# A change to a kernel

A Trainium2 kernel in raw Bass. Each change is traced through the code before it is run; then its result is given, and at the end why.

## The inputs

From the reference program:

~~~python
D_MODEL = 1024
BATCH = 1
SEQ = 1024
DEPTH = 1
PLE_DIM = 256
EPS = 1e-6
N_HEADS = 8
QK_NOPE = 64
QK_ROPE = 32
QK_HEAD = QK_NOPE + QK_ROPE
V_HEAD = 64
Q_LORA = 256
KV_LORA = 128
ROPE_THETA = 10000.0
Q_BLOCK = 128
ATTN_WIDTH = N_HEADS * V_HEAD
POOL_WINDOWS = (2, 4, 8, 16)
POOL_GROUPS = 4
POOL_WIDTH = 512
POOL_GROUP_DIM = POOL_WIDTH // POOL_GROUPS
N_EXPERTS = 32
TOP_K = 4
D_EXPERT = 1024
SWIGLU_ALPHA = 1.702
SWIGLU_LIMIT = 7.0
EXPERT_BLOCK = 128
IN_SPLITS = (Q_LORA, Q_LORA + KV_LORA, Q_LORA + KV_LORA + QK_ROPE,
             Q_LORA + KV_LORA + QK_ROPE + POOL_WIDTH)
IN_PROJ_WIDTH = Q_LORA + KV_LORA + QK_ROPE + POOL_WIDTH + 2 * D_MODEL
kernel_name = "hybrid_mla_pool_moe_ple_block"
~~~

The reference program's inputs, by name, type and shape:

~~~text
x: float32 [1, 1024, 1024]
p: float32 [1, 1, 1024, 256]
positions: int32 [1, 1024]
g_mix: float32 [1, 1024]
w_in: float32 [1, 1024, 2976]
g_q_lat: float32 [1, 256]
w_q_b: float32 [1, 256, 768]
g_kv_lat: float32 [1, 128]
w_kv_b: float32 [1, 128, 1024]
g_q_head: float32 [1, 96]
g_k_nope: float32 [1, 64]
g_k_rope: float32 [1, 32]
w_pool: float32 [1, 4, 128, 128]
pool_scale: float32 [1, 512]
w_attn_out: float32 [1, 512, 1024]
w_pool_out: float32 [1, 512, 1024]
w_o: float32 [1, 1024, 1024]
g_ffn: float32 [1, 1024]
w_router: float32 [1, 1024, 32]
b_router: float32 [1, 32]
w_gate_up: float32 [1, 32, 1024, 2048]
b_gate_up: float32 [1, 32, 2048]
w_down: float32 [1, 32, 1024, 1024]
b_down: float32 [1, 32, 1024]
g_ple: float32 [1, 1024]
w_ple_gate: float32 [1, 1024, 1024]
w_ple: float32 [1, 256, 1024]
~~~

## The kernel

This version passes the check below. Parts that the changes do not touch are left out, as marked.

~~~python
from contextlib import ExitStack
import numpy as np
import concourse.bass as bass
from concourse import mybir
ALU = mybir.AluOpType
ACT = mybir.ActivationFunctionType
AX = mybir.AxisListType
F32 = mybir.dt.float32
BF16 = mybir.dt.bfloat16
I32 = mybir.dt.int32
U32 = mybir.dt.uint32
P = 128
# ... lines 13 to 16 left out
TOP_K = 4
POOL_WINDOWS = (2, 4, 8, 16)
NEG = -1e30
BANK = 512
# ... lines 21 to 24 left out
def ahead_loop(eng, tiles, ready, begin, finish):
    def tile(n, b):
        begin(n, b)
        ready(n + 1, 1 - b)
        finish(n, b)
    ready(0, 0)
    tile(0, 0)
    with eng.Fori(0, tiles // 2 - 1) as i:
        tile(2 * i + 1, 1)
        tile(2 * i + 2, 0)
    begin(tiles - 1, 1)
    finish(tiles - 1, 1)
def nothing(n, b):
    pass
def pair_loop(eng, tiles, body, first=0):
    with eng.Fori(first // 2, tiles // 2) as i:
        for b in (0, 1):
            body(2 * i + b, b)
def view(arena, start, *dims):
    flat = arena[:, start:start + int(np.prod(dims))]
    if len(dims) == 1:
        return flat
    names = "abc"[:len(dims)]
    return flat.rearrange(
        f"p ({' '.join(names)}) -> p {' '.join(names)}", **{n: d for n, d in zip(names, dims)})
def build(nc, x, p, positions, g_mix, w_in, g_q_lat, w_q_b, g_kv_lat, w_kv_b, g_q_head, g_k_nope,
          g_k_rope, w_pool, pool_scale, w_attn_out, w_pool_out, w_o, g_ffn, w_router, b_router,
          w_gate_up, b_gate_up, w_down, b_down, g_ple, w_ple_gate, w_ple, out):
    S, D = x.shape[1:]
    T = S // P
    K = D // P
# ... lines 56 to 60 left out
    V = w_kv_b.shape[2] // H - NOPE
# ... lines 62 to 66 left out
    E = w_router.shape[2]
    FF = w_down.shape[2]
    KF = FF // P
    PLE = p.shape[3]
    KP = PLE // P
# ... lines 72 to 76 left out
    x2d, out2d = x[0], out[0]
    w_in, w_q_b, w_kv_b, w_attn_out, w_pool_out, w_o = (
        a[0] for a in (w_in, w_q_b, w_kv_b, w_attn_out, w_pool_out, w_o))
    w_gate_up, w_down, w_ple_gate, w_ple, p2d = w_gate_up[0], w_down[0], w_ple_gate[0], w_ple[0], p[0, 0]
    x1_dram = nc.dram_tensor("x1_rows", [S, D], F32).ap()
# ... lines 82 to 85 left out
    with ExitStack() as top:
        def sb(name, shape, dt=F32, ctx=top):
            return ctx.enter_context(nc.sbuf_tensor(name, shape, dt))
        arena_w = sb("arena_w", [P, 3 * 8192])
        arena_h = sb("arena_h", [P, 8192])
        arena_m = sb("arena_m", [P, 8192])
        arena_a = sb("arena_a", [P, 8192])
        ident = sb("ident", [P, P])
        gain_row = sb("gain_row", [P, D])
# ... lines 95 to 97 left out
        dest_all = sb("dest_all", [P, T, TOP_K], I32)
        gates_all = sb("gates_all", [P, T, TOP_K])
# ... lines 100 to 102 left out
        banks = [top.enter_context(nc.psum_tensor(f"bank{i}", [P, BANK], F32)) for i in range(8)]
        always = top.enter_context(nc.semaphore("always"))
        def wait_value(eng, sem, value):
            if not isinstance(value, int):
                value = eng.to_reg(value)
                eng.wait_ge(always, 1)
            eng.wait_ge(sem, value)
# ... lines 110 to 128 left out
            def sem(n):
                if n not in sems:
                    sems[n] = ctx.enter_context(nc.semaphore(f"{name}_{n}"))
                return sems[n]
# ... lines 133 to 135 left out
        def front():
            ctx, sem = stage("front")
            PAD = POOL_WINDOWS[-1]
            with ctx:
# ... lines 140 to 189 left out
                with nc.Block() as block:
# ... lines 191 to 197 left out
                        sp.dma_start(xt[1], x2d[P:2 * P, :]).then_inc(sem("x1"), 16)
# ... lines 199 to 222 left out
                                           base=0, pattern=[[-1, P]], channel_multiplier=1).then_inc(sem("ident"), 1)
# ... lines 224 to 276 left out
                        def turn(n):
                            pe.wait_ge(sem("xn_ready"), n + 1)
                            if n >= 2:
                                pe.wait_ge(sem("latT"), n - 1)
                            if n >= 3:
                                pe.wait_ge(sem("mixed"), n - 2)
                            for k in range(K):
                                t = pe.transpose((TP0, TP1)[k // 4][:, (k % 4) * P:(k % 4 + 1) * P],
                                                 xt[n % 2][:, k * P:(k + 1) * P], ident[:, :])
                            t.then_inc(sem("xT_psum"), 1)
# ... lines 287 to 343 left out
                        pe.wait_ge(sem("ident"), 1)
# ... lines 345 to 399 left out
                        def scale(n):
                            b = n % 2
                            act.wait_ge(sem(f"x{b}"), 16 * (n // 2 + 1))
                            act.activation(junk_x, xt[b], ACT.Square, scale=float(D) ** -0.5, accum_out=ms[b]).then_inc(sem("a_ms"), 1)
                            act.wait_ge(sem("a_ms"), n + 1)
                            act.activation(rms[b], ms[b], ACT.Sqrt, bias=eps[:, :]).then_inc(sem("rms"), 1)
                        def turn(n):
                            act.wait_ge(sem("xT_psum"), n + 1)
                            act.activation(hT[:, 0:4, columns(n)], TP0[:, :].rearrange("p (k t) -> p k t", t=P), ACT.Copy).then_inc(sem("hT_act"), 1)
# ... lines 409 to 482 left out
                        def gate(n, j, order):
                            act.wait_ge(sem("gates_psum"), order)
                            act.activation(gate_first[n][j], GATES[n][j][:, :], ACT.Sigmoid)
# ... lines 486 to 492 left out
                    def _(dve):
# ... lines 494 to 528 left out
                        def scale(n):
                            b = n % 2
                            dve.wait_ge(sem("rms"), n + 1)
                            dve.reciprocal(rstd[b], rms[b]).then_inc(sem("v_rstd"), 1)
                            if n == 0:
                                dve.wait_ge(sem("gain"), 16)
                            dve.wait_ge(sem("v_rstd"), n + 1)
                            dve.scalar_tensor_tensor(xt[b], xt[b], rstd[b], gain_row[:, :], ALU.mult, ALU.mult).then_inc(sem("xn_ready"), 1)
                        def turn(n):
                            dve.wait_ge(sem("xT_psum"), n + 1)
                            dve.tensor_copy(hT[:, 4:8, columns(n)], TP1[:, :].rearrange("p (k t) -> p k t", t=P)).then_inc(sem("hT_dve"), 1)
# ... lines 540 to 574 left out
                        def windows(n):
# ... lines 576 to 590 left out
                            for g, window in enumerate(POOL_WINDOWS):
                                first = PAD + (window if n == 0 else 0)
# ... lines 593 to 625 left out
        def attend():
            ctx, sem = stage("att")
            with ctx:
# ... lines 629 to 638 left out
                SCALE = float(1.0 / np.sqrt(HD))
                score = [banks[0:2], banks[2:4]]
                turn = banks[4:6]
                obank = banks[6:8]
                AHEAD = 2
                with nc.Block() as block:
                    @block.sync
                    def _(sp):
# ... lines 647 to 649 left out
                    def _(pool):
# ... lines 651 to 679 left out
                    def _(pe):
# ... lines 681 to 688 left out
                        def scores(h, b, s):
# ... lines 690 to 694 left out
                            for j in range(0, width, BANK):
                                w = min(BANK, width - j)
                                last = j + w == width
                                m = pe.matmul(score[s % 2][j // BANK][:, 0:w], qTh[b][0:HD, s * P:(s + 1) * P], kTh[b][0:HD, j:j + w],
                                              start=True, stop=not last, skip_group_check=True)
                            m = pe.matmul(score[s % 2][s // 4][:, w - P:w], identb[:, :], maskb[:, :], start=False, stop=True,
                                          skip_group_check=True)
# ... lines 702 to 746 left out
                    def _(act):
# ... lines 748 to 751 left out
                        def exps(h, s):
# ... lines 753 to 755 left out
                            pair = score[s % 2]
                            if two:
                                act.activation(prob[s % 2][:, 0:BANK], pair[0][:, :], ACT.Exp, bias=negmax[s % 2], scale=SCALE,
                                               accum_out=total[s % 2])
                                act.activation(prob[s % 2][:, BANK:(s + 1) * P], pair[1][:, 0:(s - 3) * P], ACT.Exp, bias=negmax[s % 2],
                                               scale=SCALE, accum_out=total2[s % 2]).then_inc(sem("exps"), 1)
                            else:
                                act.activation(prob[s % 2][:, 0:n1], pair[0][:, 0:n1], ACT.Exp, bias=negmax[s % 2], scale=SCALE,
                                               accum_out=total[s % 2]).then_inc(sem("exps"), 1)
# ... lines 765 to 780 left out
                        def keep_out(h, b, pair, half):
                            wait_value(act, sem("o_psum"), 2 * h + (half + 1))
                            rows = attnT[b * V:(b + 1) * V, bass.ds(pair, 1), :].rearrange("p o s -> p (o s)")
# ... lines 784 to 796 left out
                    def _(dve):
# ... lines 798 to 800 left out
                        def maxes(h, s):
                            wait_value(dve, sem("scores"), T * h + (s + 1))
                            pair = score[s % 2]
# ... lines 804 to 838 left out
        def merge():
            ctx, sem = stage("merge")
            with ctx:
                WB = 8192
# ... lines 843 to 846 left out
                sig = [[view(arena_w, WB + 6144 + 512 * (2 * n + j), BANK) for j in (0, 1)] for n in (0, 1)]
                prod = [[view(arena_w, WB + 8192 + 512 * (2 * n + j), BANK) for j in (0, 1)] for n in (0, 1)]
                with nc.Block() as block:
                    @block.sync
                    def _(sp):
# ... lines 852 to 855 left out
                        def load(c, b):
                            s = sem(f"w{b}")
                            sp.dma_start(wga[b], w_in[:, columns(GATE_A, c)].rearrange("(k p) n -> p k n", p=P)).then_inc(s, 16)
                            sp.dma_start(wgp[b], w_in[:, columns(GATE_P, c)].rearrange("(k p) n -> p k n", p=P)).then_inc(s, 16)
                            sp.dma_start(wya[b], w_attn_out[:, columns(0, c)].rearrange("(k p) n -> p k n", p=P)).then_inc(s, 16)
                            sp.dma_start(wyp[b], w_pool_out[:, columns(0, c)].rearrange("(k p) n -> p k n", p=P)).then_inc(s, 16)
# ... lines 862 to 869 left out
                    def _(pe):
                        def column(c, b):
                            wait_value(pe, sem(f"w{b}"), 32 * c + 32 * b)
                            for n in (0, 1):
                                ga, gp, ya, yp = banks[4 * n:4 * n + 4]
                                half = slice(n * BANK, (n + 1) * BANK)
# ... lines 876 to 894 left out
                    def _(act):
# ... lines 896 to 900 left out
                                    act.activation(sig[n][j], banks[4 * n + j][:, :], ACT.Sigmoid).then_inc(sem("sig"), 1)
# ... lines 902 to 906 left out
                    def _(dve):
# ... lines 908 to 913 left out
                                wait_value(dve, sem("sig"), 4 * c + (2 * n - 2))
# ... lines 915 to 924 left out
                    def _(pool):
# ... lines 926 to 931 left out
        def route():
            ctx, sem = stage("route")
            with ctx:
                w_out = view(arena_w, 0, K, D)
                xt = [view(arena_a, D * b, D) for b in (0, 1)]
                x1 = [view(arena_a, D * (2 + b), D) for b in (0, 1)]
                h2 = [view(arena_a, D * (4 + b), D) for b in (0, 1)]
                junk = view(arena_a, D * 6, D)
# ... lines 940 to 945 left out
                part = view(arena_h, 5130, 1)
                ms, rms, rstd = (view(arena_h, 5132 + j, 1) for j in range(3))
# ... lines 948 to 956 left out
                dst = [view(arena_h, 5576 + 4 * b, TOP_K).bitcast(I32) for b in (0, 1)]
# ... lines 958 to 970 left out
                key, cls, oh, first, shift_e, nit = (view(arena_a, 7840 + E * j, E) for j in range(6))
# ... lines 972 to 980 left out
                TB0, TB1, LG, RK = banks[4:8]
                with nc.Block() as block:
                    @block.sync
                    def _(sp):
# ... lines 985 to 991 left out
                        def store(n, b):
                            wait_value(sp, sem("h2_ready"), n + 1)
                            sp.dma_start(x1_dram[bass.ds(n * P, P), :], x1[b]).then_inc(sem("stored"), 16)
                            sp.dma_start(h2_dram[bass.ds(n * P, P), :], h2[b]).then_inc(sem("stored"), 16)
                            wait_value(sp, sem("stored"), 32 * n + 32)
                            sp.sem_inc(sem("rows_free"), 1)
                        sp.sem_inc(sem("rows_free"), 2)
# ... lines 999 to 1011 left out
                    def _(pool):
# ... lines 1013 to 1027 left out
                            wait_value(pool, sem("dst"), n + 1)
# ... lines 1029 to 1044 left out
                        pool.wait_ge(sem("stored"), 32 * T)
# ... lines 1046 to 1048 left out
                    def _(pe):
# ... lines 1050 to 1064 left out
                        def turn(n, b):
                            wait_value(pe, sem("h2_ready"), n + 1)
                            for k in range(K):
                                m = pe.transpose((TB0, TB1)[k // 4][:, (k % 4) * P:(k % 4 + 1) * P], h2[b][:, k * P:(k + 1) * P], ident[:, :])
                            m.then_inc(sem("h2T_psum"), 1)
# ... lines 1070 to 1088 left out
                    def _(act):
                        def norm(n, b):
                            wait_value(act, sem("x1_sum"), n + 1)
                            act.activation(junk, x1[b], ACT.Square, scale=float(D) ** -0.5, accum_out=ms).then_inc(sem("ms"), 1)
                            wait_value(act, sem("ms"), n + 1)
                            act.activation(rms, ms, ACT.Sqrt, bias=eps[:, :]).then_inc(sem("rms"), 1)
                        def keep(n, b):
                            wait_value(act, sem("h2T_psum"), n + 1)
                            act.activation(h2T[b][:, 0:4, :].rearrange("p k t -> p (k t)"), TB0[:, :], ACT.Copy).then_inc(sem("h2T"), 1)
# ... lines 1098 to 1111 left out
                    def _(dve):
# ... lines 1113 to 1123 left out
                        def norm(n, b):
                            wait_value(dve, sem("x1_psum"), n + 1)
                            wait_value(dve, sem(f"x{b}"), 8 * n + (16 - 8 * b))
                            wait_value(dve, sem("rows_free"), n + 1)
                            for j in (0, 1):
                                half = slice(j * BANK, (j + 1) * BANK)
                                m = dve.tensor_tensor(x1[b][:, half], banks[2 * b + j][:, :], xt[b][:, half], ALU.add)
                            m.then_inc(sem("x1_sum"), 1)
                            wait_value(dve, sem("rms"), n + 1)
                            dve.reciprocal(rstd, rms).then_inc(sem("rstd"), 1)
                            wait_value(dve, sem("rstd"), n + 1)
                            dve.scalar_tensor_tensor(h2[b], x1[b], rstd, gain_row[:, :], ALU.mult, ALU.mult).then_inc(sem("h2_ready"), 1)
# ... lines 1136 to 1160 left out
                            dve.tensor_copy(dst[b], destf).then_inc(sem("dst"), 1)
# ... lines 1162 to 1219 left out
        CT = CW // P
# ... lines 1221 to 1224 left out
        w_gu_here = [top.enter_context(nc.semaphore(f"w_gu{c}")) for c in range(CH)]
        w_dn_here = top.enter_context(nc.semaphore("w_dn"))
        def load_gate_up(eng, e, c):
            for w, at in ((wg, c * CW), (wu, FF + c * CW)):
                eng.dma_start(w[c], w_gate_up[bass.ds(e, 1)][:, :, at:at + CW].rearrange("o (k p) n -> p (o k) n", p=P)).then_inc(w_gu_here[c], 16)
        def load_down(eng, e):
            eng.dma_start(wd, w_down[bass.ds(e, 1)].rearrange("o (k p) n -> p (o k) n", p=P)).then_inc(w_dn_here, 16)
        REST = WIDTH - P
        xg = view(arena_a, 0, D)
        QUARTERS = P // REST
        QW = D // QUARTERS
        xq = view(arena_a, D, QW)
        idx_a = view(arena_m, 11 * WIDTH + 32, 1).bitcast(I32)
        idx_b = view(arena_m, 11 * WIDTH + 33, 1).bitcast(I32)
        idx_q = view(arena_m, 11 * WIDTH + 34, 1).bitcast(I32)
        rows_listed, rows_here, rows_split = (top.enter_context(nc.semaphore(n)) for n in ("rows_listed", "rows_here", "rows_split"))
        h2_quarters = h2_dram.rearrange("s (q w) -> (s q) w", w=QW)
        def gather_rows(pool, slot, i):
            pool.dma_start(idx_a, list_dram[bass.ds(slot, P), :]).then_inc(rows_listed, 16)
            for q in range(QUARTERS):
                pool.dma_start(idx_b[q * REST:(q + 1) * REST, :], list_dram[bass.ds(slot + P, REST), :]).then_inc(rows_listed, 16)
            wait_value(pool, rows_listed, 80 * i + 80)
            pool.tensor_scalar(idx_q, idx_b, float(QUARTERS), quarter[:, :], ALU.mult, ALU.add).then_inc(rows_split, 1)
            pool.indirect_dma_start(xg, None, h2_dram, bass.IndirectOffsetOnAxis(idx_a, 0)).then_inc(rows_here, 16)
# ... lines 1249 to 1254 stand in the diff
                y_a = view(arena_a, 2 * D, D)
                y_b = view(arena_a, 3 * D, 2, P)
                xT = view(arena_a, 4 * D, K, WIDTH)
                actT = view(arena_a, 4 * D + K * WIDTH, KF, WIDTH)
                gc, sg, gs = ([view(arena_m, WIDTH * (2 * j + b), WIDTH) for b in (0, 1)] for j in range(3))
                uc = [view(arena_m, WIDTH * (8 + j), WIDTH) for j in range(3)]
                bias = view(arena_m, 11 * WIDTH, 3 * K)
                yT = view(arena_m, 12 * WIDTH, K, P)
# ... lines 1263 to 1268 stand in the diff
                def n_items(eng):
                    return field(eng, 0, 2 + len(WIDTHS), E, E + S * TOP_K // WIDTH)
                with nc.Block() as block:
                    @block.sync
                    def _(sp):
                        def load(i):
                            e = field(sp, i, 0, 0, E - 1)
                            for c in range(CH):
                                wait_value(sp, sem("gu_psum"), KF * i + (CT * c + CT - KF))
                                load_gate_up(sp, e, c)
                            wait_value(sp, sem("dn_psum"), K * i)
# ... lines 1280 to 1290 stand in the diff
                        with pool.Fori(0, n) as i:
                            wait_value(pool, sem("x_psum"), 2 * i + 2)
                            gather_rows(pool, field(pool, i + 1, 1, 0, SLOTS - P), i + 1)
                    @block.tensor
                    def _(pe):
                        def turn_x(i, rest):
                            wait_value(pe, rows_here, 32 * i + 32)
                            if not isinstance(i, int):
                                wait_value(pe, sem("y_kept"), 3 * i)
                            if rest:
                                for h in (0, 1):
                                    pe.transpose(x_rest[:, h * P:(h + 1) * P], xq[:, h * P:(h + 1) * P], ident[:, :])
                            for j, bank in enumerate(x_bank):
                                for h in range(4):
                                    d = 4 * j + h
                                    m = pe.transpose(bank[:, h * P:(h + 1) * P], xg[:, d * P:(d + 1) * P], ident[:, :])
                                m.then_inc(sem("x_psum"), 1)
                        def gate_up(i, width):
                            wait_value(pe, sem("xT_act"), 2 * i + 2)
                            wait_value(pe, sem("xT_dve"), i + 1)
                            for f in range(KF):
                                c, at = f // CT, (f % CT) * P
                                if f % CT == 0:
                                    wait_value(pe, w_gu_here[c], 32 * i + 32)
                                if f >= 3:
                                    wait_value(pe, sem("gu_read"), KF * i + (f - 2))
# ... lines 1317 to 1323 left out
                        def down(i, width):
                            def part(d, k):
# ... lines 1326 to 1334 left out
                            part(0, KF - 1).then_inc(sem("dn_psum"), 1)
# ... lines 1336 to 1340 left out
                            for d in range(2, K):
                                wait_value(pe, sem("yT"), K * i + d)
                                for k in range(KF):
                                    m = part(d, k)
# ... lines 1345 to 1347 left out
                                if d == 4:
                                    wait_value(pe, sem("xT_act"), 2 * i + 4)
                                turn_y(K * i + d, d - 1, width > P)
                        def turn_y(before, d, rest):
                            wait_value(pe, sem("yT"), before + 1)
                            at = slice((d % 4) * P, (d % 4 + 1) * P)
                            if rest and d % 4 == 3:
                                h = d // 4
                                pe.transpose(YB[:, h * P:(h + 1) * P], yR[:, 4 * h:4 * h + 4, :].rearrange("p k t -> p (k t)"), ident[:, :])
                            pe.transpose(YA[:, at], yT[:, d, :], ident[:, :]).then_inc(sem("y_psum"), 1)
                        def item(i, width):
                            gate_up(i, width)
                            turn_x(i + 1, width > P)
                            down(i, width)
                        bounds = [field(pe, 0, 3 + j, j + 1, E + S * TOP_K // WIDTH) for j in range(len(WIDTHS))]
                        n = bounds[-1]
                        turn_x(0, True)
                        for first, end, width in zip([0] + bounds[:-1], bounds, WIDTHS):
# ... lines 1366 to 1371 stand in the diff
                            wait_value(act, sem("x_psum"), 2 * i + 1)
                            act.activation(xT[:, 0:4, 0:P], TX[:, :].rearrange("p (k t) -> p k t", t=P), ACT.Copy).then_inc(sem("xT_act"), 1)
                            act.activation(xT[:, :, P:WIDTH].rearrange("p (j h) r -> p h j r", h=2),
                                           x_rest[:, 0:2 * P].rearrange("p (h j r) -> p h j r", h=2, r=REST), ACT.Copy).then_inc(sem("xT_act"), 1)
                        n = n_items(act)
                        act.sem_inc(sem("stored"), 48)
                        act.sem_inc(sem("y_kept"), 3)
                        keep_x(0)
                        with act.Fori(0, n) as i:
                            for f in range(KF):
                                wait_value(act, sem("gc"), KF * i + (f + 1))
                                act.activation(sg[f % 2], gc[f % 2], ACT.Sigmoid, scale=SWIGLU_ALPHA).then_inc(sem("sg"), 1)
                            keep_x(i + 1)
                            wait_value(act, sem("stored"), 48 * i + 48)
                            for half in (0, 1):
                                wait_value(act, sem("y_psum"), K * i + (4 * half + 5))
                                at = slice(half * BANK, (half + 1) * BANK)
                                act.activation(y_a[:, at], YA[:, :], ACT.Copy).then_inc(sem("y_kept"), 1)
                            act.activation(y_b.rearrange("p h c -> p (h c)"), YB[:, 0:2 * P], ACT.Copy).then_inc(sem("y_kept"), 1)
                            row = field(act, i, 2, 0, ROWS)
                            wait_value(act, sem("y_kept"), 3 * i + 6)
                            act.dma_start(y_dram[bass.ds(row, P), :], y_a).then_inc(sem("stored"), 16)
                            for h in (0, 1):
                                to = y_dram[bass.ds(row + P, REST), h * BANK:(h + 1) * BANK]
                                act.dma_start(to.rearrange("r (j c) -> j r c", c=P), y_b[:, h, :]).then_inc(sem("stored"), 16)
                        wait_value(act, sem("stored"), 48 * n + 48)
                    @block.vector
                    def _(dve):
# ... lines 1400 to 1406 left out
                        with dve.Fori(0, n) as i:
                            e = field(dve, i, 0, 0, E - 1)
                            dve.tensor_copy(bias[:, 0:KF], bias_gu[:, bass.ds(e * (2 * KF), KF)])
                            dve.tensor_scalar(bias[:, KF:2 * KF], bias_gu[:, bass.ds(e * (2 * KF) + KF, KF)], 1.0, None, ALU.add)
                            dve.tensor_copy(bias[:, 2 * KF:2 * KF + K], bias_dn[:, bass.ds(e * K, K)]).then_inc(sem("bias"), 1)
                            wait_value(dve, sem("bias"), i + 1)
                            def swiglu(f):
                                wait_value(dve, sem("sg"), KF * i + (f + 1))
                                dve.tensor_tensor(gs[f % 2], gc[f % 2], sg[f % 2], ALU.mult).then_inc(sem("gs"), 1)
                                wait_value(dve, sem("gs"), KF * i + (f + 1))
                                dve.scalar_tensor_tensor(actT[:, f, :], uc[f % 3], 1.0 - SWIGLU_LIMIT, gs[f % 2], ALU.max, ALU.mult).then_inc(sem("act"), 1)
                            for f in range(KF):
                                wait_value(dve, sem("gu_psum"), KF * i + (f + 1))
                                bank = GU[f % 3]
                                dve.tensor_scalar(gc[f % 2], bank[:, 0:WIDTH], bias[:, f:f + 1], SWIGLU_LIMIT, ALU.add, ALU.min).then_inc(sem("gc"), 1)
                                dve.tensor_scalar(uc[f % 3], bank[:, WIDTH:2 * WIDTH], bias[:, KF + f:KF + f + 1], 1.0 + SWIGLU_LIMIT,
                                                  ALU.add, ALU.min).then_inc(sem("gu_read"), 1)
                                if f:
                                    swiglu(f - 1)
                            swiglu(KF - 1)
                            keep_x(i + 1)
                            for d in range(K):
                                wait_value(dve, sem("dn_psum"), K * i + (d + 1))
                                if d == 0:
                                    wait_value(dve, sem("y_psum"), K * i + 1)
                                dve.tensor_scalar(yR[:, d, :], DN[d % 2][:, P:WIDTH], bias[:, 2 * KF + d:2 * KF + d + 1], None, ALU.add)
# ... lines 1433 to 1575 stand in the diff
        route()
        experts()
        combine()
INS = ["x", "p", "positions", "g_mix", "w_in", "g_q_lat", "w_q_b", "g_kv_lat", "w_kv_b", "g_q_head",
       "g_k_nope", "g_k_rope", "w_pool", "pool_scale", "w_attn_out", "w_pool_out", "w_o", "g_ffn",
       "w_router", "b_router", "w_gate_up", "b_gate_up", "w_down", "b_down", "g_ple", "w_ple_gate", "w_ple"]
def kernel(**inputs):
# ... lines 1583 to 1595 left out
~~~

## The check

Each version is built for the chip and then run in the instruction-level simulator with its race detector on. The run must end, and the outputs must be finite and agree with the reference within bounds. A version can fail by a data race, a semaphore race, a deadlock, NaN or inf, wrong values, a read of memory that it has not written, or a refusal by the build. The simulator fills memory that was never written with NaN and refuses most reads of bytes that still belong to an earlier tile.

## Change 1, to the kernel above

~~~diff
--- before.py
+++ after.py
@@ -1249,6 +1249,17 @@
             wait_value(pool, rows_split, i + 1)
             pool.indirect_dma_start(xq, None, h2_quarters, bass.IndirectOffsetOnAxis(idx_q, 0)).then_inc(rows_here, 16)
             wait_value(pool, rows_here, 32 * i + 32)
+        w_emb = view(arena_m, 4096, KP, D)
+        p_rows = view(arena_m, 6144, T, PLE)
+        pT = view(arena_w, 22 * D, KP, S)
+        emb = view(arena_a, 0, T, D)
+        emb_made, emb_kept = (top.enter_context(nc.semaphore(n)) for n in ("emb_made", "emb_kept"))
+        def embed(pe, n, pair):
+            for j, bank in enumerate(pair):
+                for k in range(KP):
+                    m = pe.matmul(bank[:, :], pT[:, k, n * P:(n + 1) * P], w_emb[:, k, j * BANK:(j + 1) * BANK],
+                                  start=(k == 0), stop=(k == KP - 1))
+            m.then_inc(emb_made, 1)
         def experts():
             ctx, sem = stage("ex")
             with ctx:
@@ -1263,6 +1274,7 @@
                 yR = view(arena_m, 12 * WIDTH + K * P, K, REST)
                 GU, TX, DN, YA, YB = banks[0:3], banks[3], banks[4:6], banks[6], banks[7]
                 x_rest, x_bank = YB, (TX, YA)
+                p_bank = (TX, GU[2], DN[0], DN[1])
                 def field(eng, i, f, lo, hi):
                     where = i * ITEM_FIELDS + f
                     return eng.value_load(items[0:1, bass.ds(where, 1)], min_val=lo, max_val=hi)
@@ -1280,11 +1292,12 @@
                             load_down(sp, e)
                         sp.wait_ge(rows_here, 32)
                         sp.dma_start(view(arena_h, 0, K, D), w_ple_gate.rearrange("(k p) n -> p k n", p=P)).then_inc(sem("ple"), 16)
-                        sp.dma_start(view(arena_m, 4096, KP, D), w_ple.rearrange("(k p) n -> p k n", p=P)).then_inc(sem("ple"), 16)
+                        sp.dma_start(w_emb, w_ple.rearrange("(k p) n -> p k n", p=P)).then_inc(sem("ple"), 16)
+                        sp.dma_start(p_rows, p2d.rearrange("(t p) n -> p t n", p=P)).then_inc(sem("ple"), 16)
                         sp.dma_start(gain_row[:, :], g_ple[0].partition_broadcast(P)).then_inc(sem("ple"), 16)
                         with sp.Fori(1, n_items(sp)) as i:
                             load(i)
-                        sp.wait_ge(sem("ple"), 48)
+                        sp.wait_ge(sem("ple"), 64)
                     @block.gpsimd
                     def _(pool):
                         n = n_items(pool)
@@ -1366,6 +1379,16 @@
                             with pe.Fori(first, end) as i:
                                 item(i, width)
                         turn_y(K * n, K - 1, True)
+                        pe.wait_ge(sem("ple"), 64)
+                        wait_value(pe, sem("xT_act"), 2 * n + 2)
+                        wait_value(pe, sem("gu_read"), KF * n)
+                        for q, bank in enumerate(p_bank):
+                            half, k = q // 2, q % 2
+                            for j in range(4):
+                                m = pe.transpose(bank[:, j * P:(j + 1) * P], p_rows[:, 4 * half + j, k * P:(k + 1) * P], ident[:, :])
+                            m.then_inc(sem("p_psum"), 1)
+                        pe.wait_ge(sem("pT"), KP)
+                        embed(pe, 0, (GU[0], GU[1]))
                     @block.scalar
                     def _(act):
                         def keep_x(i):
@@ -1433,143 +1456,183 @@
                                 dve.tensor_scalar(yT[:, d, :], DN[d % 2][:, 0:P], bias[:, 2 * KF + d:2 * KF + d + 1], None, ALU.add
                                                   ).then_inc(sem("yT"), 1)
                             wait_value(dve, sem("yT"), K * i + (K + 1))
+                        for q, bank in enumerate(p_bank):
+                            half, k = q // 2, q % 2
+                            dve.wait_ge(sem("p_psum"), q + 1)
+                            dve.tensor_copy(pT[:, k, half * BANK:(half + 1) * BANK], bank[:, :]).then_inc(sem("pT"), 1)
         def combine():
             ctx, sem = stage("comb")
             with ctx:
                 w_gate = view(arena_h, 0, K, D)
-                w_emb = view(arena_m, 4096, KP, D)
                 yg = [[view(arena_w, D * (4 * b + j), D) for j in range(TOP_K)] for b in (0, 1)]
-                x1, x2, xn, outt = ([view(arena_w, D * (8 + 2 * j + b), D) for b in (0, 1)] for j in range(4))
-                xnT = [view(arena_w, D * (16 + b), K, P) for b in (0, 1)]
-                pt = [view(arena_m, 6144 + PLE * b, PLE) for b in (0, 1)]
-                pT = [view(arena_m, 6144 + PLE * (2 + b), KP, P) for b in (0, 1)]
-                sig, junk = view(arena_w, D * 20, D), view(arena_m, 0, D)
-                dst = [view(arena_w, D * 21 + 4 * b, TOP_K).bitcast(I32) for b in (0, 1)]
-                gts = [view(arena_w, D * 21 + 8 + 4 * b, TOP_K) for b in (0, 1)]
-                ms, rms, rstd = (view(arena_w, D * 21 + 16 + j, 1) for j in range(3))
-                TB0, TB1, TP = banks[0:3]
-                gate_bank, emb_bank = banks[4:6], banks[6:8]
+                x1, xn, outt, xnT_flat = ([view(arena_w, D * (8 + 2 * j + b), D) for b in (0, 1)] for j in range(4))
+                x2 = [view(arena_w, D * (16 + b), D) for b in range(3)]
+                sig, junk = view(arena_w, D * 19, D), view(arena_m, 0, D)
+                dst = [view(arena_w, D * 20 + 4 * b, TOP_K).bitcast(I32) for b in (0, 1)]
+                gts = [view(arena_w, D * 20 + 8 + 4 * b, TOP_K) for b in (0, 1)]
+                ms, rms, rstd = (view(arena_w, D * 20 + 16 + j, 1) for j in range(3))
+                TB = banks[2:4]
+                gate_banks = (banks[4:6], banks[6:8])
+                emb_banks = [banks[at:at + 2] for at in (0, 4, 6, 0, 4, 6, 0, 6)]
+                halves = [slice(j * BANK, (j + 1) * BANK) for j in (0, 1)]
+                def pieces(n):
+                    if n < T - 1:
+                        return halves
+                    return [halves[0], slice(BANK, BANK + BANK // 2), slice(BANK + BANK // 2, D)]
+                xnT = [view(arena_w, D * (14 + b), K, P) for b in (0, 1)]
                 with nc.Block() as block:
                     @block.sync
                     def _(sp):
-                        for b in (0, 1):
-                            if b:
-                                sp.wait_ge(sem("y0"), 64)
-                            sp.dma_start(x1[b], x1_dram[b * P:(b + 1) * P, :]).then_inc(sem(f"x{b}"), 16)
-                            sp.dma_start(pt[b], p2d[b * P:(b + 1) * P, :]).then_inc(sem(f"x{b}"), 16)
-                        def store(n, b):
-                            wait_value(sp, sem("out"), n + 1)
-                            sp.dma_start(out2d[bass.ds(n * P, P), :], outt[b]).then_inc(sem("stored"), 16)
-                            wait_value(sp, sem("stored"), 16 * n + 16)
-                            sp.sem_inc(sem("rows_free"), 1)
-                        sp.sem_inc(sem("rows_free"), 2)
-                        with sp.Fori(0, T // 2 - 1) as i:
-                            for b in (0, 1):
-                                wait_value(sp, sem("summed"), 2 * i + (b + 1))
-                                wait_value(sp, sem("xnT_psum"), 2 * i + (b + 1))
-                                rows = bass.ds(i * (2 * P) + (2 + b) * P, P)
-                                sp.dma_start(x1[b], x1_dram[rows, :]).then_inc(sem(f"x{b}"), 16)
-                                sp.dma_start(pt[b], p2d[rows, :]).then_inc(sem(f"x{b}"), 16)
-                                store(2 * i + b, b)
-                        store(T - 2, 0)
-                        store(T - 1, 1)
+                        def load(n):
+                            if n >= 2:
+                                sp.wait_ge(sem("summed"), n - 1)
+                            sp.dma_start(x1[n % 2], x1_dram[n * P:(n + 1) * P, :]).then_inc(sem(f"x{n % 2}"), 16)
+                        load(0)
+                        sp.wait_ge(sem("y0_3"), 16)
+                        load(1)
+                        for n in range(T):
+                            if n + 2 < T:
+                                load(n + 2)
+                            for j, part in enumerate(pieces(n)):
+                                sp.wait_ge(sem("out"), 2 * n + j + 1)
+                                sp.dma_start(out2d[n * P:(n + 1) * P, part], outt[n % 2][:, part]).then_inc(sem(f"stored{n % 2}"), 16)
+                        sp.wait_ge(sem("stored0"), 32 * (T // 2))
+                        sp.wait_ge(sem("stored1"), 32 * (T // 2) + 16)
                     @block.gpsimd
                     def _(pool):
-                        def gather(n, b):
-                            if not isinstance(n, int):
-                                wait_value(pool, sem("summed"), n - 1)
-                            pool.tensor_copy(gts[b], gates_all[:, bass.ds(n, 1), :].rearrange("p o k -> p (o k)")).then_inc(sem("dst"), 1)
-                            pool.tensor_copy(dst[b], dest_all[:, bass.ds(n, 1), :].rearrange("p o k -> p (o k)")).then_inc(sem("dst"), 1)
-                            wait_value(pool, sem("dst"), 2 * n + 2)
+                        for n in range(T):
+                            b = n % 2
+                            if n >= 2:
+                                pool.wait_ge(sem("summed"), n - 1)
+                            pool.tensor_copy(gts[b], gates_all[:, n, :]).then_inc(sem("dst"), 1)
+                            pool.tensor_copy(dst[b], dest_all[:, n, :]).then_inc(sem("dst"), 1)
+                            pool.wait_ge(sem("dst"), 2 * n + 2)
                             for j in range(TOP_K):
                                 pool.indirect_dma_start(yg[b][j], None, y_dram[0:ROWS, :], bass.IndirectOffsetOnAxis(dst[b][:, j:j + 1], 0)
-                                                        ).then_inc(sem(f"y{b}"), 16)
-                        gather(0, 0)
-                        gather(1, 1)
-                        pair_loop(pool, T, gather, first=2)
+                                                        ).then_inc(sem(f"y{b}_{j}"), 16)
                     @block.vector
                     def _(dve):
-                        def norm(n, b):
-                            wait_value(dve, sem(f"x{b}"), 16 * n + (32 - 16 * b))
-                            wait_value(dve, sem(f"y{b}"), 32 * n + (64 - 32 * b))
+                        def sum_rows(n):
+                            b = n % 2
+                            dve.wait_ge(sem(f"x{b}"), 16 * (n // 2 + 1))
                             for j in range(TOP_K):
                                 last = j == TOP_K - 1
-                                dve.scalar_tensor_tensor(x2[b], yg[b][j], gts[b][:, j:j + 1], x1[b] if j == 0 else x2[b],
+                                dve.wait_ge(sem(f"y{b}_{j}"), 16 * (n // 2 + 1))
+                                if j:
+                                    dve.wait_ge(sem("part"), 3 * n + j)
+                                dve.scalar_tensor_tensor(x2[n % 3], yg[b][j], gts[b][:, j:j + 1], x1[b] if j == 0 else x2[n % 3],
                                                          ALU.mult, ALU.add).then_inc(sem("summed" if last else "part"), 1)
-                                if last:
-                                    wait_value(dve, sem("summed"), n + 1)
-                                else:
-                                    wait_value(dve, sem("part"), 3 * n + (j + 1))
-                            wait_value(dve, sem("rms"), n + 1)
+                        def scale(n):
+                            dve.wait_ge(sem("rms"), n + 1)
                             dve.reciprocal(rstd, rms).then_inc(sem("rstd"), 1)
-                            wait_value(dve, sem("rstd"), n + 1)
-                            dve.scalar_tensor_tensor(xn[b], x2[b], rstd, gain_row[:, :], ALU.mult, ALU.mult).then_inc(sem("xn"), 1)
-                        def keep(n, b):
-                            wait_value(dve, sem("xnT_psum"), n + 1)
-                            dve.tensor_copy(xnT[b][:, 4:8, :].rearrange("p k t -> p (k t)"), TB1[:, :]).then_inc(sem("xnT"), 1)
-                        def finish(n, b):
-                            wait_value(dve, sem("sig"), 2 * n + 2)
-                            wait_value(dve, sem("emb_psum"), n + 1)
-                            wait_value(dve, sem("rows_free"), n + 1)
-                            for j in (0, 1):
-                                half = slice(j * BANK, (j + 1) * BANK)
-                                dve.tensor_tensor(outt[b][:, half], emb_bank[j][:, :], sig[:, half], ALU.mult).then_inc(sem("gated"), 1)
-                            wait_value(dve, sem("gated"), 2 * n + 2)
-                            dve.tensor_tensor(outt[b], outt[b], x2[b], ALU.add).then_inc(sem("out"), 1)
-                            wait_value(dve, sem("out"), n + 1)
-                        def ready(n, b):
-                            norm(n, b)
-                            keep(n, b)
-                        ahead_loop(dve, T, ready, nothing, finish)
+                            dve.wait_ge(sem("rstd"), n + 1)
+                            dve.scalar_tensor_tensor(xn[n % 2], x2[n % 3], rstd, gain_row[:, :], ALU.mult, ALU.mult).then_inc(sem("xn"), 1)
+                        def keep(n):
+                            dve.wait_ge(sem("xnT_psum"), n + 1)
+                            dve.tensor_copy(xnT_flat[n % 2][:, halves[1]], TB[1][:, :]).then_inc(sem("xnT_dve"), 1)
+                        def finish(n):
+                            b = n % 2
+                            if n == 0:
+                                dve.wait_ge(emb_kept, 2 * T)
+                            if n >= 2:
+                                dve.wait_ge(sem(f"stored{b}"), 32 * (n // 2))
+                            for j, part in enumerate(pieces(n)):
+                                dve.wait_ge(sem("sig"), 2 * n + j + 1)
+                                dve.tensor_tensor(outt[b][:, part], emb[:, n, part], sig[:, part], ALU.mult).then_inc(sem("gated"), 1)
+                                dve.wait_ge(sem("gated"), 2 * n + j + 1)
+                                dve.tensor_tensor(outt[b][:, part], outt[b][:, part], x2[n % 3][:, part], ALU.add).then_inc(sem("out"), 1)
+                        sum_rows(0)
+                        scale(0)
+                        keep(0)
+                        sum_rows(1)
+                        scale(1)
+                        keep(1)
+                        for n in range(T):
+                            if n + 2 < T:
+                                sum_rows(n + 2)
+                                scale(n + 2)
+                            finish(n)
+                            if n + 2 < T:
+                                keep(n + 2)
                     @block.scalar
                     def _(act):
-                        def norm(n, b):
-                            wait_value(act, sem("summed"), n + 1)
-                            act.activation(junk, x2[b], ACT.Square, scale=float(D) ** -0.5, accum_out=ms).then_inc(sem("ms"), 1)
-                            wait_value(act, sem("ms"), n + 1)
+                        def norm(n):
+                            act.wait_ge(sem("summed"), n + 1)
+                            if n:
+                                act.wait_ge(sem("rstd"), n)
+                            act.activation(junk, x2[n % 3], ACT.Square, scale=float(D) ** -0.5, accum_out=ms).then_inc(sem("ms"), 1)
+                            act.wait_ge(sem("ms"), n + 1)
                             act.activation(rms, ms, ACT.Sqrt, bias=eps[:, :]).then_inc(sem("rms"), 1)
-                        def keep(n, b):
-                            wait_value(act, sem("xnT_psum"), n + 1)
-                            act.activation(xnT[b][:, 0:4, :].rearrange("p k t -> p (k t)"), TB0[:, :], ACT.Copy).then_inc(sem("xnT"), 1)
-                            act.activation(pT[b].rearrange("p k t -> p (k t)"), TP[:, 0:KP * P], ACT.Copy).then_inc(sem("xnT"), 1)
-                        def gate(n, b):
-                            wait_value(act, sem("gate_psum"), n + 1)
-                            if isinstance(n, int) and n == T - 1:
-                                act.wait_ge(sem("out"), T - 1)
-                            for j in (0, 1):
-                                act.activation(sig[:, j * BANK:(j + 1) * BANK], gate_bank[j][:, :], ACT.Sigmoid).then_inc(sem("sig"), 1)
-                        def ready(n, b):
-                            norm(n, b)
-                            keep(n, b)
-                        ahead_loop(act, T, ready, nothing, gate)
+                        def keep(n):
+                            act.wait_ge(sem("xnT_psum"), n + 1)
+                            act.activation(xnT_flat[n % 2][:, halves[0]], TB[0][:, :], ACT.Copy).then_inc(sem("xnT_act"), 1)
+                        def keep_embedding(n):
+                            act.wait_ge(emb_made, n + 1)
+                            for half, bank in zip(halves, emb_banks[n]):
+                                act.activation(emb[:, n, half], bank[:, :], ACT.Copy).then_inc(emb_kept, 1)
+                        def gate(n):
+                            if n:
+                                act.wait_ge(sem("out"), 2 * n)
+                            for j, part in enumerate(pieces(n)):
+                                act.wait_ge(sem("gate_psum"), 2 * n + j + 1)
+                                at = slice(part.start % BANK, part.start % BANK + part.stop - part.start)
+                                act.activation(sig[:, part], gate_banks[n % 2][part.start // BANK][:, at], ACT.Sigmoid).then_inc(sem("sig"), 1)
+                        for n in range(4):
+                            keep_embedding(n)
+                        norm(0)
+                        keep_embedding(4)
+                        keep(0)
+                        keep_embedding(5)
+                        keep_embedding(6)
+                        norm(1)
+                        keep_embedding(7)
+                        keep(1)
+                        for n in range(T):
+                            if n + 2 < T:
+                                norm(n + 2)
+                            gate(n)
+                            if n + 2 < T:
+                                keep(n + 2)
                     @block.tensor
                     def _(pe):
-                        def turn(n, b):
-                            wait_value(pe, sem("xn"), n + 1)
-                            wait_value(pe, sem(f"x{b}"), 16 * n + (32 - 16 * b))
+                        def embedding(n):
+                            if n >= 3:
+                                pe.wait_ge(emb_kept, 2 * (n - 2) if n < T - 1 else 2 * (n - 1))
+                            embed(pe, n, emb_banks[n])
+                        def turn(n):
+                            pe.wait_ge(sem("xn"), n + 1)
+                            if n:
+                                pe.wait_ge(sem("xnT_act"), n)
+                                pe.wait_ge(sem("xnT_dve"), n)
                             for k in range(K):
-                                pe.transpose((TB0, TB1)[k // 4][:, (k % 4) * P:(k % 4 + 1) * P], xn[b][:, k * P:(k + 1) * P], ident[:, :])
-                            for k in range(KP):
-                                m = pe.transpose(TP[:, k * P:(k + 1) * P], pt[b][:, k * P:(k + 1) * P], ident[:, :])
+                                m = pe.transpose(TB[k // 4][:, (k % 4) * P:(k % 4 + 1) * P], xn[n % 2][:, k * P:(k + 1) * P], ident[:, :])
                             m.then_inc(sem("xnT_psum"), 1)
-                        def gate(n, b):
-                            wait_value(pe, sem("xnT"), 3 * n + 3)
-                            if not (isinstance(n, int) and n == 0):
-                                wait_value(pe, sem("sig"), 2 * n)
-                            for j in (0, 1):
+                        def gate(n, parts):
+                            for part in parts:
+                                at = slice(part.start % BANK, part.start % BANK + part.stop - part.start)
                                 for k in range(K):
-                                    m = pe.matmul(gate_bank[j][:, :], xnT[b][:, k, :], w_gate[:, k, j * BANK:(j + 1) * BANK],
-                                                  start=(k == 0), stop=(k == K - 1))
-                            m.then_inc(sem("gate_psum"), 1)
-                        def embed(n, b):
-                            if isinstance(n, int) and n == T - 1:
-                                pe.wait_ge(sem("out"), T - 1)
-                            for j in (0, 1):
-                                for k in range(KP):
-                                    m = pe.matmul(emb_bank[j][:, :], pT[b][:, k, :], w_emb[:, k, j * BANK:(j + 1) * BANK],
-                                                  start=(k == 0), stop=(k == KP - 1))
-                            m.then_inc(sem("emb_psum"), 1)
-                        ahead_loop(pe, T, turn, gate, embed)
+                                    m = pe.matmul(gate_banks[n % 2][part.start // BANK][:, at], xnT[n % 2][:, k, :], w_gate[:, k, part],
+                                                  start=(k == 0), stop=(k == K - 1), skip_group_check=True)
+                                m.then_inc(sem("gate_psum"), 1)
+                        for n in range(1, 6):
+                            embedding(n)
+                        turn(0)
+                        embedding(6)
+                        for n in range(T):
+                            pe.wait_ge(sem("xnT_act"), n + 1)
+                            pe.wait_ge(sem("xnT_dve"), n + 1)
+                            if n == 0:
+                                pe.wait_ge(emb_kept, 2 * 5)
+                            if n == 1:
+                                pe.wait_ge(emb_kept, 2 * T)
+                            if n >= 2:
+                                pe.wait_ge(sem("sig"), 2 * n - 2)
+                            gate(n, pieces(n)[:1])
+                            if n == 0:
+                                embedding(7)
+                            if n + 1 < T:
+                                turn(n + 1)
+                            gate(n, pieces(n)[1:])
         front()
         attend()
         merge()
~~~

### Trace

1. Hunks in order.
 - Shared views: `w_emb` (arena_m 4096..6144), `p_rows` (arena_m 6144..8192), `pT` (arena_w 22D..24D), `emb` (all of arena_a), semaphores `emb_made` and `emb_kept`, and helper `embed`.
 - Experts: `p_bank` = banks 3, 2, 4, 5.
 - Experts sync: one more DMA on `ple`, with the wait raised from 48 to 64.
 - Experts PE tail: three waits, 16 transposes on `p_psum`, a wait on `pT`, and `embed` of tile 0 into banks 0 and 1.
 - Experts DVE tail: four copies into `pT`.
 - Combine: fully unrolled, new arena_w map, triple `x2`, per-gather semaphores `y{b}_{j}`, split stores, new bank plan, and three pieces for tile 7.

2. Space. D = 1024 and arena_w is 24D. Combine uses `yg` 0..8D, `x1` 8..10, `xn` 10..12, `outt` 12..14, `xnT` 14..16, `x2` 16..19, `sig` 19..20, small items from 20D, and `pT` 22..24. These are disjoint. The reshape with r=REST forces 8*REST = 256, so REST = 32 and WIDTH = 160. The printed experts views in arena_m end at 1920+1024+256 = 3200, below 4096. Where `items` and the bias tables live is left out.

3. `ple`: four DMAs (gate, `w_emb`, `p_rows`, gain) give 64, the full total, so no partial count can satisfy the PE wait.

4. Are the experts banks free at the tail? ACT makes n+1 `keep_x` calls of 2 increments, so `xT_act` 2n+2 frees TX. `gu_read` 8n covers GU. `turn_y(K * n, K - 1, True)` waits `yT` 8n+1, matching the DVE's last wait `K * i + (K + 1)` at i=n-1; that covers both DN banks, because each `yR` op precedes its `yT` op on the FIFO DVE. None of these waits needs the new PE work, so no cycle forms.

5. `pT` overlays what is probably a weight buffer. The DVE writes it after `p_psum`, which PE increments after all its expert matmuls, and PE matmuls complete in order. Sync's last load is item n-1, already consumed. `wait_ge(sem("pT"), KP)` with KP=2 covers q=0,1, token columns 0..511 for both k; `embed` of tile 0 reads columns 0..127. Copies q=2,3 read banks 4 and 5 while PE writes 0 and 1, so no bank is shared. Transposed block j lands at token tile 4*half+j, which is the right order.

6. Embedding banks in combine. Tiles 0..7 use 0,4,6,0,4,6,0,6 as first bank.
 - Tile 3 waits `emb_kept` 2 (tile 0 kept), tile 4 waits 4, tile 5 waits 6 and tile 6 waits 8 (tile 3 kept).
 - Tile 7 waits 12 (tile 5 kept).
 - Gate 0 on banks 4:6 waits 10 (tile 4 kept), and gate 1 on 6:8 waits 16 (tile 7 kept). The values are exact.

7. Deadlock at the start? ACT keeps 0..3, then `norm(0)`, 4, `keep(0)`, 5, 6, `norm(1)`, 7, `keep(1)`. PE does 1..5, `turn(0)`, 6, the first piece of gate 0, 7, `turn(1)`, the second piece. `keep_embedding(7)` needs PE past gate 0's first piece, which needs `keep(0)` and `emb_kept` 10, both earlier on ACT. `turn(1)` needs `norm(1)`, ahead of tile 7's copy. It progresses. At a middle trip, n=3, ACT runs `norm(5)` (after `summed` 6), then `gate(3)` (`out` 6 from `finish(2)`), then `keep(5)`. PE supplies `gate_psum` 8 after `turn(4)`, whose inputs precede this. That also moves.

8. Reuse of SBUF. `sum_rows(n+2)` writes the `x2` slot of tile n-1: SP issues `load(n+2)` only after it has waited `out` 2n, so the DVE's wait on `x{b}` covers `finish(n-1)`, and ACT's Square finished before `rms` was incremented. `xn[n%2]` is rewritten after `keep(n+1)` saw `xnT_psum` n+2. ACT's `keep(n+2)` follows `gate_psum` 2n+2, and the DVE's follows `sig` 2n+2, so gate n's reads of `xnT` are over. `sig` is rewritten after `out` 2n. `rms` is protected by `rstd` n.

9. The removed DVE waits on `summed` and `out`: the reads after writes are now held by `part` 3n+j, by `rms` (which implies `summed`), by `rstd`, and by `gated` 2n+j+1. The same-engine write-after-read pairs on `x2` and `rstd` are held by waits through other engines: `x2` by `x{b}`, whose load SP issues after `out` 2n, and `rstd` by `rms`, which ACT increments after `summed`.

10. DMA counts. Each `y{b}_{j}` carries one DMA per tile, and `summed` n-1 stands before reuse. `stored0` ends at 4*32 = 128, and `stored1` at 96+48 = 144 = 32*4+16. `finish(2)` waits 32, tile 0's whole store, before tile 2's stores can exist. All close.

11. Last trip, n=7. `pieces(7)` gives 0:512, 512:768, 768:1024. `gate_banks[1]` is banks 6:8, so pieces 1 and 2 both map to bank 7, at columns 0:256 and 256:512. Do the flags lose data? Piece 2's `start=(k == 0)` clears bits for bank 7, but piece 1's group is complete and only bits are cleared. The values survive.

12. Does anything keep ACT's read of piece 1 apart from PE's writes of piece 2? PE issues eight matmuls for piece 1, `m.then_inc(sem("gate_psum"), 1)` (value 16), then eight more for piece 2 with no wait between. ACT's `act.wait_ge(sem("gate_psum"), 2 * n + j + 1)` is 16 for j=1, and it then reads bank 7 columns 0:256 on all partitions. Piece 2 finishes only at 17, which that read does not await. The sole PE wait before this trip's gate is `sig` 12, about gates 0..5. So a PE write and an ACT read of one bank in the same quadrants are unordered. The Trainium skill (PSUM page) says different columns do not help: two engines on one bank and quadrant collide, and guarding must be by bank.

13. Can `out` 14 separate them? `act.wait_ge(sem("out"), 2 * n)` may delay ACT, but nothing in PE's stream ties piece 2 to it in either direction. For n<7 each piece has its own bank (gate 6: banks 4 and 5), so only this trip is exposed.

14. Weighing. Space, counts, start-up and reuse all close on printed lines; the unseen placement near arena_m 6144 stays open. The fault that stands is bank 7 in tile 7: PE writes 256:512 while ACT may read 0:256. No bytes overlap, so a purely byte-wise detector would let it through with correct values, which keeps a pass quite possible. By the bank rule it is a PSUM conflict, and the forecast is a data race of that kind.

Verdict before the run: it fails with a data race (chance of passing: 45 in 100).

### Result

The version failed with a data race.

~~~text
PsumBankConflict: PSUM bank conflict (core 0): Activation READ(bank7) and the earlier PE WRITE(bank7) both use PSUM bank 7, partitions 0-31, and nothing orders them: the earlier instruction is PE instruction #9048 and engine Activation is only synchronized with PE instructions through #9040.
Prior Instruction I-9393 :  PE Matmult out=[dt.float32@bank7_set+256:[[512, 128], [1, 256]]] in=[dt.float32@arena_h_set+7936:[[8192, 128], [1, 256]], dt.float32@arena_w_set+16256:[[24576, 128], [1, 128]]] start_tensor_calc=False stop_tensor_calc=True tile_size=(128, 128) tile_position=(0, 0)  update:S[comb_gate_psum]++1
Current Instruction I-9110 : ACT Activation wait:S[comb_gate_psum]>=16 out=[dt.float32@arena_w_set+19968:[[24576, 128], [1, 256]]] in=[dt.float32@bank7_set:[[512, 128], [1, 256]], 0, 1, 0] func=ActivationFunctionType.Sigmoid  update:S[comb_sig]++1
~~~

## Trying a fix

Step 12 found this: the message's Activation, waiting `comb_gate_psum` 16, reads bank7; the conflicting PE write is #9048, eight instructions past the synchronized #9040, at `bank7_set+256`. The last piece needs another bank; bank 0 is free once PE has waited `emb_kept` 16, without delaying PE.

~~~diff
--- before.py
+++ after.py
@@ -1480,4 +1480,7 @@
                         return halves
                     return [halves[0], slice(BANK, BANK + BANK // 2), slice(BANK + BANK // 2, D)]
+                def gate_out(n, part):
+                    bank = banks[0] if part.start % BANK else gate_banks[n % 2][part.start // BANK]
+                    return bank[:, 0:part.stop - part.start]
                 xnT = [view(arena_w, D * (14 + b), K, P) for b in (0, 1)]
                 with nc.Block() as block:
@@ -1576,6 +1579,5 @@
                             for j, part in enumerate(pieces(n)):
                                 act.wait_ge(sem("gate_psum"), 2 * n + j + 1)
-                                at = slice(part.start % BANK, part.start % BANK + part.stop - part.start)
-                                act.activation(sig[:, part], gate_banks[n % 2][part.start // BANK][:, at], ACT.Sigmoid).then_inc(sem("sig"), 1)
+                                act.activation(sig[:, part], gate_out(n, part), ACT.Sigmoid).then_inc(sem("sig"), 1)
                         for n in range(4):
                             keep_embedding(n)
@@ -1610,7 +1612,6 @@
                         def gate(n, parts):
                             for part in parts:
-                                at = slice(part.start % BANK, part.start % BANK + part.stop - part.start)
                                 for k in range(K):
-                                    m = pe.matmul(gate_banks[n % 2][part.start // BANK][:, at], xnT[n % 2][:, k, :], w_gate[:, k, part],
+                                    m = pe.matmul(gate_out(n, part), xnT[n % 2][:, k, :], w_gate[:, k, part],
                                                   start=(k == 0), stop=(k == K - 1), skip_group_check=True)
                                 m.then_inc(sem("gate_psum"), 1)
~~~

Only the piece 768:1024 has a start off a multiple of `BANK`, so it alone moves to bank 0. That bank's last reader is `keep_embedding(6)`, covered by PE's wait for `emb_kept` 16 at n=1, and ACT reads the piece after `gate_psum` 17. No count changes, so no deadlock is added. A wrong value or a fault in the final stores could still show, but the run had already reached the last tile. Chance of passing: 90 in 100.

The patched version passed the check.

The run confirms that the last piece no longer shares a bank with one that ACT may be reading, and that moving it to bank 0 needs no new wait. The patch cures the fault: PE may still start that piece while ACT reads piece 1, and the three pieces, counts and split stores stay. It gives up nothing of the change, though the patched version was not run on a chip.

## Why change 1 failed

The deciding rule, in the Trainium skill's PSUM page, is that two engines must be kept apart by bank and quadrant; disjoint columns do not suffice. Before the change each half of a gate had its own bank, and `gate_psum` rose only after both halves.

A chip is exposed too: the skill says that overlapping accesses raise `PSUM_COLLISION` and mostly give the reader wrong data, disjoint columns included. Whether these two would overlap in time is not run.

The trace in hindsight. The forecast was right. Step 12 decided it, on the bank mapping of step 11.

Step 12 has one false phrase: "The sole PE wait before this trip's gate is `sig` 12". PE also waits for `xnT_act` 8 and `xnT_dve` 8 there; neither orders ACT's read before piece 2, so the finding holds.

Step 14 left open whether the detector is purely byte-wise and would miss the pair; the message shows that the check works by bank. The doubt about the placement near arena_m 6144 rested on left-out lines. The patched version leaves those views unchanged and passed, which settles it for the simulator.

To carry over. When a PSUM result is split into smaller pieces, each with its own semaphore step, map every piece to its bank: if a reader is released after one piece while TensorE goes on to the next with nothing that orders the two, they must not share a bank and quadrant. When a piece is moved to another bank, check that its writes are ordered against every access that another engine makes to that bank and quadrant.
